# A change to a kernel

A Trainium2 kernel in Tile for eight cores. Each change is traced through the code before it is run; then its result is given, and at the end why.

## The inputs

From the reference program:

~~~python
D_MODEL = 2048
BATCH = 1
SEQ = 256
DEPTH = 1
CHUNK = 64
CONV_WIDTH = 1024
CONV_K = 3
HG_HEADS = 8
HG_DK = 128
HG_DV = 128
HG_WIDTH = HG_HEADS * HG_DK
HG_CHUNK = 16
ATT_HEADS = 8
ATT_DH = 128
ATT_WIDTH = ATT_HEADS * ATT_DH
ATT_LEFT_CHUNKS = 8
BAND = ATT_LEFT_CHUNKS + 1
MAX_REL_DIST = 256
D_FF = 4 * D_MODEL
PLE_DIM = 256
N_BRANCH = 3
EPS = 1e-6
LB_FLOOR = 1e-30
MASK_VALUE = -1e30
IN_COLS = 3 * CONV_WIDTH + 4 * HG_WIDTH + 3 * ATT_WIDTH + N_BRANCH * D_MODEL
kernel_name = "hybrid_gated_conv_hgrn2_chunkattn_encoder"
_drawn_inputs = setup_float32
def setup_float32(seed: int = 0) -> dict:
    key = jax.random.key(0)
    ks = jax.random.split(key, 20)
    f32 = jnp.float32
    def nrm(k, shape, scale):
        return jax.random.normal(k, shape, f32) * scale
    return {
        "x": nrm(ks[0], (BATCH, SEQ, D_MODEL), 1.0),
        "p": nrm(ks[1], (DEPTH, BATCH, SEQ, PLE_DIM), 1.0),
        "w_in": nrm(ks[2], (DEPTH, D_MODEL, IN_COLS), D_MODEL ** -0.5),
        "conv_w": nrm(ks[3], (DEPTH, CONV_K, CONV_WIDTH), CONV_K ** -0.5),
        "hg_lb_logits": nrm(ks[4], (DEPTH, HG_WIDTH), 0.5),
        "hg_norm_g": 1.0 + nrm(ks[5], (DEPTH, HG_DV), 0.02),
        "att_rel_bias": nrm(ks[6], (DEPTH, ATT_HEADS, 2 * MAX_REL_DIST + 1), 0.2),
        "w_branch": nrm(ks[7], (DEPTH, N_BRANCH, CONV_WIDTH, D_MODEL), CONV_WIDTH ** -0.5),
        "w_o": nrm(ks[8], (DEPTH, D_MODEL, D_MODEL), D_MODEL ** -0.5),
        "w_ff1": nrm(ks[9], (DEPTH, D_MODEL, D_FF), D_MODEL ** -0.5),
        "w_ff2": nrm(ks[10], (DEPTH, D_FF, D_MODEL), D_FF ** -0.5),
        "w_ple_in": nrm(ks[11], (DEPTH, PLE_DIM, D_MODEL), PLE_DIM ** -0.5),
        "w_ple_gate": nrm(ks[12], (DEPTH, D_MODEL, D_MODEL), D_MODEL ** -0.5),
        "g_mix": 1.0 + nrm(ks[13], (DEPTH, D_MODEL), 0.02),
        "g_ff": 1.0 + nrm(ks[14], (DEPTH, D_MODEL), 0.02),
        "g_ple": 1.0 + nrm(ks[15], (DEPTH, D_MODEL), 0.02),
        "g_final": 1.0 + nrm(ks[16], (D_MODEL,), 0.02),
    }
def setup_float32(seed=0):
    import zlib
    import numpy as np
    out = dict(_drawn_inputs(seed))
    spreads = {}
    factors = {'hg_norm_g': 8.0, 'att_rel_bias': 4.234, 'g_ff': 3.489, 'g_ple': 8.0, 'g_final': 2.904}
    for name, (base, spread) in spreads.items():
        noise = np.random.default_rng([zlib.crc32(name.encode()), seed]).standard_normal(out[name].shape)
        drawn = base * np.exp(spread * noise) if base else spread * noise
        out[name] = __import__('jax').numpy.asarray(drawn.astype(out[name].dtype))
    for name, factor in factors.items():
        out[name] = (out[name] * factor).astype(out[name].dtype)
    return out
def setup_inputs():
    return {k: jnp.asarray(v).astype(jnp.bfloat16) for k, v in setup_float32(0).items()}
~~~

## The kernel

This version passes the check below. Lines that stand in the diff are not repeated here, as marked.

~~~python
import ml_dtypes
import numpy as np
from concourse import bass, mybir
F32 = mybir.dt.float32
BF = mybir.dt.bfloat16
AF = mybir.ActivationFunctionType
OP = mybir.AluOpType
GROUPS = [list(range(8))]
EPS = 1e-6
LOG_FLOOR = float(np.log(np.float32(1e-30)))
def input_shard_spec():
    c = ("core_a", "core_b", "hbm")
    return {
# ... lines 14 to 20 stand in the diff
        "att_rel_bias": (None, c, None),
        "g_ff": (None, c),
        "g_ple": (None, c),
        "g_final": (c,),
    }
def _consts():
    s = np.arange(128)[:, None]
    t = np.arange(128)[None, :]
    blocks = [(s == t), np.ones((128, 128), bool)]
    for l in range(7):
        b = 1 << l
        blocks.append((s // (2 * b) == t // (2 * b)) & ((s // b) % 2 == 0) & ((t // b) % 2 == 1))
    blocks.append(s == t)
    blocks.append(s + t == 127)
    return np.concatenate([x.astype(ml_dtypes.bfloat16) for x in blocks], axis=1)
def kernel(tc, ins, outs):
    nc = tc.nc
    out = outs[0]
    pid = nc.sync.partition_id()
    PE, V, S, P = nc.tensor, nc.vector, nc.scalar, nc.gpsimd
    with (
        tc.sbuf_pool(name="keep", bufs=1) as kp,
        tc.sbuf_pool(name="wts", bufs=16) as wp,
        tc.sbuf_pool(name="tmp", bufs=2) as tp,
        tc.psum_pool(name="pmm", bufs=5) as pm,
        tc.psum_pool(name="paux", bufs=3) as pa,
    ):
        def keep(shape, dt, name, tag=None):
            return kp.tile(shape, dt, name=name, tag=tag or name)
        def mm_tile(shape, dt=F32):
            return pm.tile(shape, dt, name="mm", tag="mm")
# ... lines 52 to 77 stand in the diff
        def load_head(g):
            w = wtile()
            src = w_in[0, :, bass.ds(pid * 128 + g * 1024, 128)].rearrange("(k p) c -> p k c", p=128)
            nc.sync.dma_start(out=w[:].rearrange("p (k c) -> p k c", c=128), in_=src)
            return w[:].rearrange("p (k c) -> p k c", c=128)
        def load_cols(src):
            w = wtile()
# ... lines 85 to 91 stand in the diff
                inc = cc.remote_dma_broadcast_einops(dst, src, remote_sem=sem, repeat="R p f -> S p R f")
                cc.wait_inc(sem, inc, acquire=[dst])
            def gather1(dst, src):
# ... lines 95 to 132 stand in the diff
                    PE.matmul(ps[:], w[:, k, :], xT[:, k, :], start=k == 0, stop=k == 15)
                return ps
            def proj_N(w, name):
                v = keep([128, 2, 128], BF, name)
                ps = mm_tile([128, 2, 128])
                for t in range(2):
                    for k in range(16):
# ... lines 140 to 177 stand in the diff
            S.activation(az[:], ps_z[:], AF.Abs)
            S.activation(az[:], az[:], AF.Exp, scale=-1.0)
            S.activation(az[:], az[:], AF.Ln, bias=one1[:])
            V.scalar_tensor_tensor(out=ls[:], in0=ps_z[:], scalar=0.0, in1=az[:], op0=OP.min, op1=OP.subtract)
            V.tensor_tensor(lk[:], ls[:], ps_z[:], OP.subtract)
            kb = keep([128, 256], BF, "kb")
            S.activation(kb[:], lk[:], AF.Exp)
            lf = az
            S.activation(az[:], ls[:], AF.Abs, bias=nfl[:])
            S.activation(az[:], az[:], AF.Exp, scale=-1.0)
            S.activation(az[:], az[:], AF.Ln, bias=one1[:])
# ... lines 189 to 195 stand in the diff
            for l in range(8):
                b = 1 << l
                n = 256 // (2 * b)
                gv = Gc[:].rearrange("p (n b) -> p n b", b=2 * b)
                V.tensor_tensor(D[:, l, :].rearrange("p (n b) -> p n b", b=2 * b), gv, gv[:, :, b - 1:b].to_broadcast([128, n, 2 * b]), OP.subtract)
            V.scalar_tensor_tensor(out=D[:], in0=D[:], scalar=-1.0, in1=D[:], op0=OP.mult, op1=OP.min)
            EX = keep([128, 2, 8, 256], BF, "EX", "rA")
            E, X = EX[:, 0], EX[:, 1]
            S.activation(E, D[:], AF.Exp)
            for l in range(8):
                b = 1 << l
# ... lines 207 to 218 stand in the diff
            AM = keep([128, 2, 8, 128], BF, "AM", "rB")
            for t in range(2):
                Am = AM[:, t]
                for q4 in range(2):
                    psA = aux_tile([128, 4, 128])
                    for j in range(4):
                        l = q4 * 4 + j
                        if l < 7:
                            xx = X[:, l, t * 128:(t + 1) * 128]
                            PE.matmul(psA[:, j, :], xx, xx, start=True, stop=True)
                        else:
                            PE.matmul(psA[:, j, :], kb[:, t * 128:(t + 1) * 128], qb[:, t * 128:(t + 1) * 128], start=True, stop=True)
                    V.tensor_tensor(Am[:, q4 * 4:(q4 + 1) * 4, :], psA[:], mask[:, q4 * 4:(q4 + 1) * 4, :], OP.mult)
                V.tensor_tensor(Am[:, 0:4, :], Am[:, 0:4, :], Am[:, 4:8, :], OP.add)
                V.tensor_tensor(Am[:, 0:2, :], Am[:, 0:2, :], Am[:, 2:4, :], OP.add)
                A1 = keep([128, 128], BF, f"A{t}")
                V.tensor_tensor(A1[:], Am[:, 0, :], Am[:, 1, :], OP.add)
                As.append(A1)
            psx = aux_tile([128, 128])
# ... lines 238 to 243 stand in the diff
                n = 128 * (t + 1)
                pss = aux_tile([128, n])
                PE.matmul(pss[:], qT[:, t * 128:(t + 1) * 128], kT[:, 0:n], start=True, stop=False)
                if t == 1:
                    PE.matmul(pss[:, 0:128], BT[:, 128:256], anti, start=False, stop=False)
                PE.matmul(pss[:, n - 128:n], BT[:, 0:128], anti, start=False, stop=True)
                nm = tp.tile([128, 1], F32, name="nm")
                V.tensor_reduce(out=nm[:], in_=pss[:], axis=mybir.AxisListType.X, op=OP.max, negate=True)
                pe = tp.tile([128, 256], F32, name="pexp")
                S.activation(pe[:, 0:n], pss[:], AF.Exp, bias=nm[:], accum_out=sums[:, t:t + 1])
                ri = tp.tile([128, 1], F32, name="ri")
                V.reciprocal(ri[:], sums[:, t:t + 1])
                pn = keep([128, n], BF, f"pn{t}")
                V.tensor_scalar(out=pn[:], in0=pe[:, 0:n], scalar1=ri[:], scalar2=None, op0=OP.mult)
                Pn.append(pn)
            ppt = aux_tile([128, 3, 128], BF)
            PE.transpose(ppt[:, 0, :], Pn[0][:], ident[:])
            PE.transpose(ppt[:, 1, :], Pn[1][:, 0:128], ident[:])
            PE.transpose(ppt[:, 2, :], Pn[1][:, 128:256], ident[:])
            PT = keep([128, 3, 128], BF, "PT")
            V.tensor_copy(PT[:], ppt[:])
            psy = aux_tile([128, 256])
            PE.matmul(psy[:, 0:128], v2[:, 0, :], PT[:, 0, :], start=True, stop=True)
            PE.matmul(psy[:, 128:256], v2[:, 0, :], PT[:, 1, :], start=True, stop=False)
            PE.matmul(psy[:, 128:256], v2[:, 1, :], PT[:, 2, :], start=False, stop=True)
# ... lines 269 to 301 stand in the diff
            cv = keep([128, 256], F32, "cv")
# ... lines 303 to 355 stand in the diff
                m = keep([128, 256], BF, f"mg{t}")
                for cb in range(2):
                    acc = None
# ... lines 359 to 365 stand in the diff
                            acc = tb
                        elif n == 1:
                            a2 = tp.tile([128, 128], F32, name="a2")
                            V.tensor_tensor(a2[:], acc[:], tb[:], OP.add)
                            acc = a2
                        else:
                            V.tensor_tensor(m[:, cb * 128:(cb + 1) * 128], acc[:], tb[:], OP.add)
                mg.append(m)
                gather(mga[t][:], m[:])
            h1T = []
            for t in range(2):
                h1 = keep([128, 2, 128], F32, f"h1T{t}")
                hp = keep([128, 256], BF, f"hp{t}")
                sq = tp.tile([128, 2, 128], BF, name="sq")
                for cb in range(2):
# ... lines 381 to 387 stand in the diff
                V.tensor_tensor(sq[:], h1[:], h1[:], OP.mult)
                pss = aux_tile([128, 1])
                for cb in range(2):
                    PE.matmul(pss[:], sq[:, cb, :], ones[:, 0:1], start=cb == 0, stop=cb == 1)
                ssl = keep([128, 1], F32, f"ssl{t}")
# ... lines 393 to 416 stand in the diff
                    PE.transpose(ptp[:, kk, t, :], pt_in[:, t, kk * 128:(kk + 1) * 128], ident[:])
            pT = keep([128, 2, 256], BF, "pT")
            V.tensor_copy(pT[:], ptp[:].rearrange("p k t c -> p k (t c)"))
            pls = []
            for t in range(2):
                psp = aux_tile([128, 256])
# ... lines 423 to 454 stand in the diff
                V.tensor_tensor(sq[:], h2[:], h2[:], OP.mult)
                pss = aux_tile([128, 1])
                for cb in range(2):
                    PE.matmul(pss[:], sq[:, cb, :], ones[:, 0:1], start=cb == 0, stop=cb == 1)
                ssl = keep([128, 1], F32, f"ssl2{t}")
                V.tensor_copy(ssl[:], pss[:])
                gather1(ss2a[t][:], ssl[:])
                h2b = keep([128, 2, 128], BF, f"h2b{t}")
                V.tensor_copy(h2b[:], h2[:])
                psh = aux_tile([128, 256])
# ... lines 465 to 480 stand in the diff
                V.scalar_tensor_tensor(out=h3[:], in0=th[:], scalar=1.0, in1=pls[t][:], op0=OP.add, op1=OP.mult)
                V.tensor_tensor(h3[:], h3[:], h2n[:], OP.add)
                h3p = keep([128, 256], BF, f"h3p{t}")
                V.tensor_tensor(h3p[:], h3[:], gfin[:], OP.mult)
                gather(h3a[t][:], h3p[:])
# ... lines 486 to 495 stand in the diff
~~~

## The check

Each version is built for the chip and then run in the instruction-level simulator with its race detector on. The run must end, and the outputs must be finite and agree with the reference within bounds. A version can fail by a data race, a semaphore race, a deadlock, NaN or inf, wrong values, a read of memory that it has not written, or a refusal by the build. The simulator fills memory that was never written with NaN and refuses most reads of bytes that still belong to an earlier tile. Tile gives a tile its slot at its first write; tiles of one tag take their slots in the order in which the code first writes them, while other ready work may be reordered; a deadlock over slots is found when the kernel is built.

## Change 1, to the kernel above

~~~diff
--- before.py
+++ after.py
@@ -14,7 +14,7 @@
         "w_branch": (None, None, None, c),
         "w_o": (None, None, c),
         "w_ff1": (None, None, c),
-        "w_ff2": (None, None, c),
+        "w_ff2": (None, c, None),
         "w_ple_in": (None, None, c),
         "w_ple_gate": (None, None, c),
         "conv_w": (None, None, c),
@@ -52,26 +52,28 @@
         def aux_tile(shape, dt=F32):
             return pa.tile(shape, dt, name="aux", tag="aux")
         yga = [keep([128, 8, 256], BF, f"yga{i}") for i in range(3)]
-        mga = [keep([128, 8, 256], BF, f"mga{t}", f"rM{t}") for t in range(2)]
+        mga = [keep([128, 8, 256], BF, f"mga{t}") for t in range(2)]
         hga = [keep([128, 8, 256], BF, f"hga{t}") for t in range(2)]
         ssa = [keep([128, 8], F32, f"ssa{t}") for t in range(2)]
+        rcv = [keep([128, 8, 256], BF, f"rcv{t}") for t in range(2)]
         h2ga = [keep([128, 8, 256], BF, f"h2ga{t}") for t in range(2)]
         ss2a = [keep([128, 8], F32, f"ss2a{t}") for t in range(2)]
         h3a = [keep([128, 8, 256], BF, f"h3a{t}") for t in range(2)]
         ss3a = [keep([128, 8], F32, f"ss3a{t}") for t in range(2)]
-        shared1 = yga + mga + hga + ssa
+        shared = yga + mga + hga + ssa + rcv + h2ga + ss2a + h3a + ss3a
         cst_d = nc.inline_tensor(_consts(), name="consts")
+        S.preload_act_table_set("natural_log_exp_and_others")
+        xt = keep([128, 2, 2048], BF, "xt", "rA")
+        nc.sync.dma_start(out=xt[:, 0, :], in_=ins["x"][0, 0:128, :])
         ident = keep([128, 128], BF, "ident")
-        S.dma_start(out=ident[:], in_=cst_d[:, 0:128])
-        xtt = keep([128, 2, 2048], BF, "xt", "rA")
-        xt = [xtt[:, t, :] for t in range(2)]
-        xss = keep([128, 2, 2048], BF, "xs", "rB")
-        nc.sync.dma_start(out=xt[0], in_=ins["x"][0, 0:128, :])
-        S.dma_start(out=xt[1], in_=ins["x"][0, 128:256, :])
-        gm = keep([128, 16], BF, "gm")
-        P.dma_start(out=gm[:], in_=ins["g_mix"][0, :].rearrange("(k p) -> p k", p=128))
-        gmf = keep([128, 16], F32, "gmf")
-        V.tensor_copy(gmf[:], gm[:])
+        nc.sync.dma_start(out=ident[:], in_=cst_d[:, 0:128])
+        vecs = keep([24, 128], BF, "vecs")
+        nc.sync.dma_start(out=vecs[0:16, :], in_=ins["g_mix"][0, :].rearrange("(k p) -> k p", p=128))
+        nc.sync.dma_start(out=xt[:, 1, :], in_=ins["x"][0, 128:256, :])
+        nc.sync.dma_start(out=vecs[16:18, :], in_=ins["g_ff"][0, :].rearrange("(k p) -> k p", p=128))
+        nc.sync.dma_start(out=vecs[18:20, :], in_=ins["g_ple"][0, :].rearrange("(k p) -> k p", p=128))
+        nc.sync.dma_start(out=vecs[20:23, :], in_=ins["conv_w"][0, :, :])
+        nc.sync.dma_start(out=vecs[23:24, :], in_=ins["hg_norm_g"][0, :].rearrange("(o p) -> o p", o=1))
         w_in = ins["w_in"]
         def wtile():
             return wp.tile([128, 2048], BF, name="w", tag="w")
@@ -85,7 +87,64 @@
             v = w[:].rearrange("p (k c) -> p k c", c=256)
             nc.sync.dma_start(out=v, in_=src.rearrange("(k p) c -> p k c", p=128))
             return v
-        with tc.collective(replica_groups=GROUPS, shared_outs=[s[:] for s in shared1], sems=10) as cc:
+        eps = keep([128, 1], F32, "eps")
+        V.memset(eps[:], EPS)
+        nfl = keep([128, 1], F32, "nfl")
+        V.memset(nfl[:], -LOG_FLOOR)
+        one1 = keep([128, 1], F32, "one1")
+        V.memset(one1[:], 1.0)
+        ones_f = keep([128, 256], F32, "ones_f")
+        V.memset(ones_f[:], 1.0)
+        cst = keep([128, 10 * 128], BF, "cst")
+        ones = cst[:, 0:128]
+        anti = cst[:, 9 * 128:10 * 128]
+        mask = cst[:, 128:9 * 128].rearrange("p (l t) -> p l t", l=8)
+        BT = keep([128, 256], BF, "BT")
+        gfin = keep([128, 256], BF, "gfin")
+        wpi = keep([128, 2, 256], BF, "wpi")
+        pt_in = keep([128, 2, 256], BF, "pt_in")
+        xo = keep([128, 2, 256], BF, "xo")
+        W = {}
+        def load_gate(b):
+            base = 10240 + 2048 * b
+            wv = []
+            for hk in range(2):
+                w = wtile()
+                vv = w[:].rearrange("p (k c) -> p k c", c=256)
+                nc.sync.dma_start(out=vv, in_=w_in[0, hk * 1024:(hk + 1) * 1024, bass.ds(pid * 256 + base, 256)].rearrange("(k p) c -> p k c", p=128))
+                wv.append(vv)
+            W["gate", b] = wv
+        def load_all():
+            for n, g in (("hf", 4), ("hq", 3)):
+                W[n] = load_head(g)
+            nc.sync.dma_start(out=cst[:], in_=cst_d[:, 128:1408])
+            for n, g in (("hi", 5), ("hg", 6), ("aq", 7), ("ak", 8)):
+                W[n] = load_head(g)
+            rb_ap = ins["att_rel_bias"][0, 0, :]
+            nc.sync.dma_start(out=BT[:], in_=bass.AP(tensor=rb_ap.tensor, offset=rb_ap.offset + 129, ap=[[1, 128], [1, 256]]))
+            W["av"] = load_head(9)
+            load_gate(2)
+            for n, g in (("cc", 1), ("ch", 2), ("cb", 0)):
+                W[n] = load_head(g)
+            load_gate(1)
+            load_gate(0)
+            for b in (2, 1, 0):
+                W["br", b] = load_cols(ins["w_branch"][0, b, :, :])
+            W["o"] = [load_cols(ins["w_o"][0, i * 1024:(i + 1) * 1024, :]) for i in range(2)]
+            nc.sync.dma_start(out=xo[:], in_=ins["x"][0, :, bass.ds(pid * 256, 256)].rearrange("(t p) c -> p t c", p=128))
+            for q in range(4):
+                for kh in range(2):
+                    W["f1", q, kh] = load_cols(ins["w_ff1"][0, kh * 1024:(kh + 1) * 1024, q * 256:(q + 1) * 256])
+            for k in range(8):
+                w = wtile()
+                nc.sync.dma_start(out=w[:], in_=ins["w_ff2"][0, k * 128:(k + 1) * 128, :])
+                W["f2", k] = w
+            nc.sync.dma_start(out=wpi[:], in_=ins["w_ple_in"][0, :, :].rearrange("(k p) c -> p k c", p=128))
+            nc.sync.dma_start(out=pt_in[:], in_=ins["p"][0, 0, :, :].rearrange("(t p) c -> p t c", p=128))
+            nc.sync.dma_start(out=gfin[:], in_=ins["g_final"][:].rearrange("(o c) -> o c", o=1).to_broadcast([128, 256]))
+            W["pg"] = [load_cols(ins["w_ple_gate"][0, i * 1024:(i + 1) * 1024, :]) for i in range(2)]
+        SP, ACT = mybir.EngineType.SP, mybir.EngineType.Activation
+        with tc.manual_schedule(engines={SP, ACT}), tc.collective(replica_groups=GROUPS, shared_outs=[s[:] for s in shared], sems=19) as cc:
             sems = list(cc.sems)
             def gather(dst, src):
                 sem = sems.pop()
@@ -95,38 +154,42 @@
                 sem = sems.pop()
                 inc = cc.remote_dma_broadcast_einops(dst.rearrange("p (r f) -> p r f", f=1), src, remote_sem=sem, repeat="R p f -> S p R f")
                 cc.wait_inc(sem, inc, acquire=[dst])
-            cst = keep([128, 10 * 128], BF, "cst")
-            eps = keep([128, 1], F32, "eps")
-            V.memset(eps[:], EPS)
-            nfl = keep([128, 1], F32, "nfl")
-            V.memset(nfl[:], -LOG_FLOOR)
-            one1 = keep([128, 1], F32, "one1")
-            V.memset(one1[:], 1.0)
-            ones_f = keep([128, 256], F32, "ones_f")
-            P.memset(ones_f[:], 1.0)
-            jj = keep([128, 4096], BF, "junk", "rD")
-            junk, junk2 = jj[:, 0:1024], jj[:, 1024:2048]
-            xT = keep([128, 16, 256], BF, "xT", "rX")
+            load_all()
+            pv = aux_tile([128, 24], BF)
+            PE.transpose(pv[:], vecs[:], ident[0:24, 0:24])
+            vT = keep([128, 24], F32, "vT")
+            V.tensor_copy(vT[:], pv[:])
+            gmf, gff, gple, cw = vT[:, 0:16], vT[:, 16:18], vT[:, 18:20], vT[:, 20:23]
+            ngh = keep([128, 1], F32, "ngh")
+            V.tensor_scalar(out=ngh[:], in0=vT[:, 23:24], scalar1=0.5, scalar2=None, op0=OP.mult)
+            xT = keep([128, 16, 256], BF, "xT")
+            jj = keep([128, 2048], BF, "junk")
+            dgs = []
+            NA = 1152
             for t in range(2):
                 ss = tp.tile([128, 2], F32, name="ss")
-                S.activation(junk, xt[t][:, 0:1024], AF.Square, accum_out=ss[:, 0:1])
-                V.scalar_tensor_tensor(out=junk2, in0=xt[t][:, 1024:2048], scalar=1.0, in1=xt[t][:, 1024:2048], op0=OP.mult, op1=OP.mult, accum_out=ss[:, 1:2])
+                S.activation(jj[:, 0:NA], xt[:, t, 0:NA], AF.Square, accum_out=ss[:, 0:1])
+                V.scalar_tensor_tensor(out=jj[:, NA:], in0=xt[:, t, NA:], scalar=1.0, in1=xt[:, t, NA:], op0=OP.mult, op1=OP.mult, accum_out=ss[:, 1:2])
                 st = tp.tile([128, 1], F32, name="st")
                 V.tensor_tensor(st[:], ss[:, 0:1], ss[:, 1:2], OP.add)
                 S.activation(st[:], st[:], AF.Ln, bias=eps[:], scale=1.0 / 2048)
                 r = tp.tile([128, 1], F32, name="r")
                 S.activation(r[:], st[:], AF.Exp, scale=-0.5)
-                xs = xss[:, t, :]
-                V.tensor_scalar(out=xs, in0=xt[t], scalar1=r[:], scalar2=None, op0=OP.mult)
-                for h in range(2):
-                    pt = aux_tile([128, 8, 128], BF)
-                    for k in range(8):
-                        PE.transpose(pt[:, k, :], xs[:, (h * 8 + k) * 128:(h * 8 + k + 1) * 128], ident[:])
-                    if h == 0:
-                        V.tensor_tensor(xT[:, 0:8, t * 128:(t + 1) * 128], pt[:], gm[:, 0:8].unsqueeze(2).to_broadcast([128, 8, 128]), OP.mult)
+                dg = keep([128, 128], BF, f"dgx{t}")
+                V.tensor_scalar(out=dg[:], in0=ident[:], scalar1=r[:], scalar2=None, op0=OP.mult)
+                dgs.append(dg)
+            for t in range(2):
+                for q in range(4):
+                    pt = (mm_tile if q % 2 else aux_tile)([128, 4, 128])
+                    for k in range(4):
+                        c = q * 4 + k
+                        PE.matmul(pt[:, k, :], xt[:, t, c * 128:(c + 1) * 128], dgs[t][:], start=True, stop=True)
+                    if q in (0, 2) or (t, q) == (1, 1):
+                        V.tensor_tensor(xT[:, q * 4:(q + 1) * 4, t * 128:(t + 1) * 128], pt[:], gmf[:, q * 4:(q + 1) * 4].unsqueeze(2).to_broadcast([128, 4, 128]), OP.mult)
                     else:
-                        for k in range(8):
-                            S.activation(xT[:, 8 + k, t * 128:(t + 1) * 128], pt[:, k, :], AF.Copy, scale=gmf[:, 8 + k:9 + k])
+                        for k in range(4):
+                            c = q * 4 + k
+                            S.activation(xT[:, c, t * 128:(t + 1) * 128], pt[:, k, :], AF.Copy, scale=gmf[:, c:c + 1])
             def proj_T(w):
                 ps = mm_tile([128, 256])
                 for k in range(16):
@@ -140,38 +203,7 @@
                         PE.matmul(ps[:, t, :], xT[:, k, t * 128:(t + 1) * 128], w[:, k, :], start=k == 0, stop=k == 15)
                 S.copy(v[:], ps[:])
                 return v
-            w_hf = load_head(4)
-            S.dma_start(out=cst[:], in_=cst_d[:, 128:1408])
-            ones = cst[:, 0:128]
-            anti = cst[:, 9 * 128:10 * 128]
-            mask = cst[:, 128:9 * 128].rearrange("p (l t) -> p l t", l=8)
-            w_hq = load_head(3)
-            BT = keep([128, 256], BF, "BT")
-            rb = ins["att_rel_bias"]
-            rb_ap = rb[0, 0, :]
-            S.dma_start(out=BT[:], in_=bass.AP(tensor=rb_ap.tensor, offset=rb_ap.offset + 129, ap=[[1, 128], [1, 256]]))
-            V.memset(BT[0:64, 0:64], -1e30)
-            ng = keep([128, 1], BF, "ng")
-            S.dma_start(out=ng[:], in_=ins["hg_norm_g"][0, :].rearrange("(p o) -> p o", o=1))
-            ngh = keep([128, 1], F32, "ngh")
-            V.tensor_scalar(out=ngh[:], in0=ng[:], scalar1=0.5, scalar2=None, op0=OP.mult)
-            cw = keep([128, 3], BF, "cw")
-            S.dma_start(out=cw[:], in_=ins["conv_w"][0, :, :].rearrange("j c -> c j"))
-            gff = keep([128, 2], BF, "gff")
-            S.dma_start(out=gff[:], in_=ins["g_ff"][0, :].rearrange("(b p) -> p b", p=128))
-            gple = keep([128, 2], BF, "gple")
-            S.dma_start(out=gple[:], in_=ins["g_ple"][0, :].rearrange("(b p) -> p b", p=128))
-            gfin = keep([128, 256], BF, "gfin")
-            S.dma_start(out=gfin[:], in_=ins["g_final"][:].rearrange("(o c) -> o c", o=1).to_broadcast([128, 256]))
-            w_hi = load_head(5)
-            w_av = load_head(9)
-            w_aq = load_head(7)
-            w_ak = load_head(8)
-            w_hg = load_head(6)
-            w_cc = load_head(1)
-            w_ch = load_head(2)
-            w_cb = load_head(0)
-            ps_z = proj_T(w_hf)
+            ps_z = proj_T(W["hf"])
             az = keep([128, 256], F32, "az")
             ls = keep([128, 256], F32, "ls")
             lk = keep([128, 256], F32, "lk")
@@ -189,7 +221,7 @@
             V.scalar_tensor_tensor(out=lf[:], in0=ls[:], scalar=LOG_FLOOR, in1=az[:], op0=OP.max, op1=OP.add)
             Gc = keep([128, 256], F32, "Gc")
             V.tensor_tensor_scan(Gc[:], ones_f[:], lf[:], 0.0, OP.mult, OP.add)
-            ps_q = proj_T(w_hq)
+            ps_q = proj_T(W["hq"])
             qb = keep([128, 256], BF, "qb")
             S.copy(qb[:], ps_q[:])
             D = keep([128, 8, 256], F32, "D", "rD")
@@ -207,12 +239,14 @@
                 sp = lambda a: a.rearrange("p (n two b) -> p n two b", two=2, b=b)
                 for side, m in ((0, kb), (1, qb)):
                     V.tensor_tensor(sp(X[:, l, :])[:, :, side, :], sp(E[:, l, :])[:, :, side, :], sp(m[:])[:, :, side, :], OP.mult)
-            v = proj_N(w_hi, "v")
-            v2 = proj_N(w_av, "v2")
-            ps_aq = proj_T(w_aq)
+            v = proj_N(W["hi"], "v")
+            ps_hg = proj_T(W["hg"])
+            hgc = keep([128, 256], F32, "hgc")
+            S.copy(hgc[:], ps_hg[:])
+            ps_aq = proj_T(W["aq"])
             qT = keep([128, 256], BF, "qT")
             S.mul(qT[:], ps_aq[:], 128.0 ** -0.5)
-            ps_ak = proj_T(w_ak)
+            ps_ak = proj_T(W["ak"])
             kT = keep([128, 256], BF, "kT")
             S.copy(kT[:], ps_ak[:])
             As = []
@@ -238,6 +272,29 @@
             PE.matmul(psx[:], X[:, 7, 0:128], X[:, 7, 128:256], start=True, stop=True)
             Ax = keep([128, 128], BF, "Ax")
             S.copy(Ax[:], psx[:])
+            pso = aux_tile([128, 256])
+            PE.matmul(pso[:, 0:128], v[:, 0, :], As[0][:], start=True, stop=True)
+            PE.matmul(pso[:, 128:256], v[:, 1, :], As[1][:], start=True, stop=False)
+            PE.matmul(pso[:, 128:256], v[:, 0, :], Ax[:], start=False, stop=True)
+            oc = keep([128, 256], F32, "oc")
+            S.copy(oc[:], pso[:])
+            osq = keep([128, 256], BF, "osq")
+            V.tensor_tensor(osq[:], oc[:], oc[:], OP.mult)
+            psn = aux_tile([128, 256])
+            PE.matmul(psn[:], ones, osq[:], start=True, stop=True)
+            rs = keep([128, 256], F32, "rs")
+            S.activation(rs[:], psn[:], AF.Ln, bias=eps[:], scale=1.0 / 128)
+            S.activation(rs[:], rs[:], AF.Exp, scale=-0.5)
+            V.tensor_tensor(oc[:], oc[:], rs[:], OP.mult)
+            S.preload_act_table_set("exp_and_others")
+            thg = keep([128, 256], F32, "thg")
+            S.activation(thg[:], hgc[:], AF.Tanh, scale=0.5)
+            V.scalar_tensor_tensor(out=thg[:], in0=thg[:], scalar=1.0, in1=hgc[:], op0=OP.add, op1=OP.mult)
+            yhg = keep([128, 256], BF, "yhg")
+            V.scalar_tensor_tensor(out=yhg[:], in0=oc[:], scalar=ngh[:], in1=thg[:], op0=OP.mult, op1=OP.mult)
+            gather(yga[1][:], yhg[:])
+            V.memset(BT[0:64, 0:64], -1e30)
+            v2 = proj_N(W["av"], "v2")
             sums = keep([128, 2], F32, "sums")
             Pn = []
             for t in range(2):
@@ -269,33 +326,21 @@
             yatt = keep([128, 256], BF, "yatt")
             S.copy(yatt[:], psy[:])
             gather(yga[2][:], yatt[:])
-            ps_hg = proj_T(w_hg)
-            hgc = keep([128, 256], F32, "hgc")
-            S.copy(hgc[:], ps_hg[:])
-            pso = aux_tile([128, 256])
-            PE.matmul(pso[:, 0:128], v[:, 0, :], As[0][:], start=True, stop=True)
-            PE.matmul(pso[:, 128:256], v[:, 1, :], As[1][:], start=True, stop=False)
-            PE.matmul(pso[:, 128:256], v[:, 0, :], Ax[:], start=False, stop=True)
-            oc = keep([128, 256], F32, "oc")
-            S.copy(oc[:], pso[:])
-            osq = keep([128, 256], BF, "osq")
-            V.tensor_tensor(osq[:], oc[:], oc[:], OP.mult)
-            psn = aux_tile([128, 256])
-            PE.matmul(psn[:], ones, osq[:], start=True, stop=True)
-            rs = keep([128, 256], F32, "rs")
-            S.activation(rs[:], psn[:], AF.Ln, bias=eps[:], scale=1.0 / 128)
-            S.activation(rs[:], rs[:], AF.Exp, scale=-0.5)
-            V.tensor_tensor(oc[:], oc[:], rs[:], OP.mult)
-            thg = keep([128, 256], F32, "thg")
-            S.activation(thg[:], hgc[:], AF.Tanh, scale=0.5)
-            V.scalar_tensor_tensor(out=thg[:], in0=thg[:], scalar=1.0, in1=hgc[:], op0=OP.add, op1=OP.mult)
-            yhg = keep([128, 256], BF, "yhg")
-            V.scalar_tensor_tensor(out=yhg[:], in0=oc[:], scalar=ngh[:], in1=thg[:], op0=OP.mult, op1=OP.mult)
-            gather(yga[1][:], yhg[:])
-            ps_cc = proj_T(w_cc)
+            gates = {}
+            def do_gate(b):
+                for cb in range(2):
+                    ps = mm_tile([128, 256])
+                    for k in range(16):
+                        PE.matmul(ps[:], W["gate", b][k // 8][:, k % 8, cb * 128:(cb + 1) * 128], xT[:, k, :], start=k == 0, stop=k == 15)
+                    g = keep([128, 256], F32, f"gate{b}{cb}")
+                    S.activation(g[:], ps[:], AF.Tanh, scale=0.5)
+                    V.tensor_scalar(out=g[:], in0=g[:], scalar1=0.5, scalar2=0.5, op0=OP.mult, op1=OP.add)
+                    gates[b, cb] = g
+            do_gate(2)
+            ps_cc = proj_T(W["cc"])
             ccs = keep([128, 256], F32, "ccs")
             S.copy(ccs[:], ps_cc[:])
-            ps_ch = proj_T(w_ch)
+            ps_ch = proj_T(W["ch"])
             u = keep([128, 258], F32, "u")
             V.memset(u[:, 0:2], 0.0)
             V.tensor_tensor(u[:, 2:258], ccs[:], ps_ch[:], OP.mult)
@@ -303,53 +348,12 @@
             V.tensor_scalar(out=cv[:], in0=u[:, 0:256], scalar1=cw[:, 0:1], scalar2=None, op0=OP.mult)
             V.scalar_tensor_tensor(out=cv[:], in0=u[:, 1:257], scalar=cw[:, 1:2], in1=cv[:], op0=OP.mult, op1=OP.add)
             V.scalar_tensor_tensor(out=cv[:], in0=u[:, 2:258], scalar=cw[:, 2:3], in1=cv[:], op0=OP.mult, op1=OP.add)
-            ps_cb = proj_T(w_cb)
+            ps_cb = proj_T(W["cb"])
             ycv = keep([128, 256], BF, "ycv")
             V.tensor_tensor(ycv[:], cv[:], ps_cb[:], OP.mult)
             gather(yga[0][:], ycv[:])
-            gates = {}
-            for b in range(3):
-                base = 10240 + 2048 * b
-                wv = []
-                for hk in range(2):
-                    w = wtile()
-                    vv = w[:].rearrange("p (k c) -> p k c", c=256)
-                    nc.sync.dma_start(out=vv, in_=w_in[0, hk * 1024:(hk + 1) * 1024, bass.ds(pid * 256 + base, 256)].rearrange("(k p) c -> p k c", p=128))
-                    wv.append(vv)
-                for cb in range(2):
-                    ps = mm_tile([128, 256])
-                    for k in range(16):
-                        PE.matmul(ps[:], wv[k // 8][:, k % 8, cb * 128:(cb + 1) * 128], xT[:, k, :], start=k == 0, stop=k == 15)
-                    g = keep([128, 256], F32, f"gate{b}{cb}")
-                    S.activation(g[:], ps[:], AF.Tanh, scale=0.5)
-                    V.tensor_scalar(out=g[:], in0=g[:], scalar1=0.5, scalar2=0.5, op0=OP.mult, op1=OP.add)
-                    gates[b, cb] = g
-            wbr = {}
-            for b in (2, 1, 0):
-                wbr[b] = load_cols(ins["w_branch"][0, b, :, :])
-            wo = [load_cols(ins["w_o"][0, i * 1024:(i + 1) * 1024, :]) for i in range(2)]
-            xo = keep([128, 2, 256], BF, "xo")
-            nc.sync.dma_start(out=xo[:], in_=ins["x"][0, :, bass.ds(pid * 256, 256)].rearrange("(t p) c -> p t c", p=128))
-            wf1 = []
-            for fb in range(8):
-                w = wtile()
-                vv = w[:].rearrange("p (k c) -> p k c", c=128)
-                nc.sync.dma_start(out=vv, in_=ins["w_ff1"][0, :, fb * 128:(fb + 1) * 128].rearrange("(k p) c -> p k c", p=128))
-                wf1.append(vv)
-            wf2 = {}
-            for i in range(2):
-                for a in range(4):
-                    w = wtile()
-                    vv = w[:].rearrange("p (r f c) -> p r f c", r=2, c=256)
-                    for r in range(2):
-                        rr = a * 2 + r
-                        nc.sync.dma_start(out=vv[:, r], in_=ins["w_ff2"][0, rr * 1024 + i * 512:rr * 1024 + (i + 1) * 512, :].rearrange("(f p) c -> p f c", p=128))
-                    wf2[i, a] = vv
-            wpg = [load_cols(ins["w_ple_gate"][0, i * 1024:(i + 1) * 1024, :]) for i in range(2)]
-            wpi = keep([128, 2, 256], BF, "wpi")
-            nc.sync.dma_start(out=wpi[:], in_=ins["w_ple_in"][0, :, :].rearrange("(k p) c -> p k c", p=128))
-            pt_in = keep([128, 2, 256], BF, "pt_in")
-            nc.sync.dma_start(out=pt_in[:], in_=ins["p"][0, 0, :, :].rearrange("(t p) c -> p t c", p=128))
+            do_gate(1)
+            do_gate(0)
             mg = []
             for t in range(2):
                 tt = slice(t * 128, (t + 1) * 128)
@@ -359,7 +363,7 @@
                     for n, b in enumerate((2, 1, 0)):
                         ps = mm_tile([128, 128])
                         for k in range(8):
-                            PE.matmul(ps[:], wbr[b][:, k, cb * 128:(cb + 1) * 128], yga[b][:, k, tt], start=k == 0, stop=k == 7)
+                            PE.matmul(ps[:], W["br", b][:, k, cb * 128:(cb + 1) * 128], yga[b][:, k, tt], start=k == 0, stop=k == 7)
                         tb = tp.tile([128, 128], F32, name="tb")
                         V.tensor_tensor(tb[:], ps[:], gates[b, cb][:, tt], OP.mult)
                         if n == 0:
@@ -381,7 +385,7 @@
                     ps = mm_tile([128, 128])
                     PE.matmul(ps[:], xo[:, t, cb * 128:(cb + 1) * 128], ident[:], start=True, stop=False)
                     for k in range(16):
-                        PE.matmul(ps[:], wo[k // 8][:, k % 8, cb * 128:(cb + 1) * 128], mga[t][:, k // 2, (k % 2) * 128:(k % 2 + 1) * 128], start=False, stop=k == 15)
+                        PE.matmul(ps[:], W["o"][k // 8][:, k % 8, cb * 128:(cb + 1) * 128], mga[t][:, k // 2, (k % 2) * 128:(k % 2 + 1) * 128], start=False, stop=k == 15)
                     V.tensor_scalar(out=hp[:, cb * 128:(cb + 1) * 128], in0=ps[:], scalar1=gff[:, cb:cb + 1], scalar2=None, op0=OP.mult)
                     S.copy(h1[:, cb, :], ps[:])
                 gather(hga[t][:], hp[:])
@@ -393,24 +397,19 @@
                 V.tensor_copy(ssl[:], pss[:])
                 gather1(ssa[t][:], ssl[:])
                 h1T.append(h1)
-            aga = [
-                [keep([128, 8, 512], BF, "aga00", "rX"), keep([128, 8, 512], BF, "aga01", "rD")],
-                [keep([128, 8, 512], BF, "aga10", "rA"), keep([128, 8, 512], BF, "aga11", "rB")],
-            ]
-            shared2 = aga[0] + aga[1] + h2ga + ss2a + h3a + ss3a
-        with tc.collective(replica_groups=GROUPS, shared_outs=[s[:] for s in shared2], sems=16) as cc:
-            sems = list(cc.sems)
-            for t in range(2):
+            acts = []
+            for t in range(2):
+                at = keep([128, 8, 128], BF, f"act{t}")
                 for i in range(2):
                     ps = mm_tile([128, 4, 128])
                     for f in range(4):
+                        q, c = (i * 4 + f) // 2, (f % 2) * 128
                         for k in range(16):
-                            PE.matmul(ps[:, f, :], wf1[i * 4 + f][:, k, :], hga[t][:, k // 2, (k % 2) * 128:(k % 2 + 1) * 128], start=k == 0, stop=k == 15)
-                    ap = keep([128, 512], BF, f"ap{t}{i}")
-                    rl = tp.tile([128, 512], F32, name="rl")
-                    S.activation(rl[:], ps[:].rearrange("p f c -> p (f c)"), AF.Relu)
-                    V.tensor_tensor(ap[:], rl[:], rl[:], OP.mult)
-                    gather(aga[t][i][:], ap[:])
+                            PE.matmul(ps[:, f, :], W["f1", q, k // 8][:, k % 8, c:c + 128], hga[t][:, k // 2, (k % 2) * 128:(k % 2 + 1) * 128], start=k == 0, stop=k == 15)
+                    rl = tp.tile([128, 4, 128], F32, name="rl")
+                    S.activation(rl[:], ps[:], AF.Relu)
+                    V.tensor_tensor(at[:, i * 4:(i + 1) * 4, :], rl[:], rl[:], OP.mult)
+                acts.append(at)
             ptp = aux_tile([128, 2, 2, 128], BF)
             for kk in range(2):
                 for t in range(2):
@@ -423,32 +422,34 @@
                 for kk in range(2):
                     PE.matmul(psp[:], pT[:, kk, t * 128:(t + 1) * 128], wpi[:, kk, :], start=kk == 0, stop=kk == 1)
                 pl = keep([128, 256], F32, f"pls{t}")
-                S.mul(pl[:], psp[:], 0.5)
+                V.tensor_scalar(out=pl[:], in0=psp[:], scalar1=0.5, scalar2=None, op0=OP.mult)
                 pls.append(pl)
             for t in range(2):
-                sst = tp.tile([128, 1], F32, name="sst")
-                V.tensor_reduce(out=sst[:], in_=ssa[t][:], axis=mybir.AxisListType.X, op=OP.add)
-                dg = tp.tile([128, 128], F32, name="dg")
-                V.tensor_scalar(out=dg[:], in0=ident[:], scalar1=sst[:], scalar2=None, op0=OP.mult)
-                psR = aux_tile([128, 128])
-                PE.matmul(psR[:], ones_f[:, 0:128], dg[:], start=True, stop=True)
-                R2 = keep([128, 128], F32, f"R2{t}")
-                V.tensor_scalar(out=R2[:], in0=psR[:], scalar1=1.0 / 2048, scalar2=EPS, op0=OP.mult, op1=OP.add)
+                R2 = tp.tile([128, 1], F32, name="R2")
+                V.tensor_reduce(out=R2[:], in_=ssa[t][:], axis=mybir.AxisListType.X, op=OP.add)
+                V.tensor_scalar(out=R2[:], in0=R2[:], scalar1=1.0 / 2048, scalar2=EPS, op0=OP.mult, op1=OP.add)
                 V.reciprocal(R2[:], R2[:])
-                pcs = [mm_tile([128, 128]) for _ in range(2)]
-                for i in range(2):
-                    for a in range(4):
-                        for r in range(2):
-                            for f in range(4):
-                                first = (i, a, r, f) == (0, 0, 0, 0)
-                                last = (i, a, r, f) == (1, 3, 1, 3)
-                                for cb in range(2):
-                                    PE.matmul(pcs[cb][:], wf2[i, a][:, r, f, cb * 128:(cb + 1) * 128], aga[t][i][:, a * 2 + r, f * 128:(f + 1) * 128], start=first, stop=last)
+                snd = keep([128, 4, 512], BF, f"snd{t}")
+                for c in range(4):
+                    ps = mm_tile([128, 512])
+                    for k in range(8):
+                        PE.matmul(ps[:], acts[t][:, k, :], W["f2", k][:, c * 512:(c + 1) * 512], start=k == 0, stop=k == 7)
+                    if c % 2:
+                        V.tensor_scalar(out=snd[:, c, :], in0=ps[:], scalar1=R2[:], scalar2=None, op0=OP.mult)
+                    else:
+                        S.activation(snd[:, c, :], ps[:], AF.Copy, scale=R2[:])
+                sem = sems.pop()
+                inc = cc.remote_dma_broadcast_einops(rcv[t][:], snd[:].rearrange("p c f -> p (c f)"), remote_sem=sem, rearrange="R p (S f) -> S p R f")
+                cc.wait_inc(sem, inc, acquire=[rcv[t][:]])
+            for t in range(2):
+                pcs = mm_tile([128, 2, 128])
+                for cb in range(2):
+                    for r in range(8):
+                        PE.matmul(pcs[:, cb, :], rcv[t][:, r, cb * 128:(cb + 1) * 128], ident[:], start=r == 0, stop=r == 7)
                 h2 = keep([128, 2, 128], F32, f"h2T{t}")
                 h2p = keep([128, 256], BF, f"h2p{t}")
-                for cb in range(2):
-                    V.tensor_tensor(h2[:, cb, :], pcs[cb][:], R2[:], OP.mult)
-                    V.tensor_tensor(h2[:, cb, :], h2[:, cb, :], h1T[t][:, cb, :], OP.add)
+                V.tensor_tensor(h2[:], pcs[:], h1T[t][:], OP.add)
+                for cb in range(2):
                     V.tensor_scalar(out=h2p[:, cb * 128:(cb + 1) * 128], in0=h2[:, cb, :], scalar1=gple[:, cb:cb + 1], scalar2=None, op0=OP.mult)
                 gather(h2ga[t][:], h2p[:])
                 sq = tp.tile([128, 2, 128], BF, name="sq")
@@ -465,16 +466,18 @@
                 for cb in range(2):
                     PE.matmul(psh[:, cb * 128:(cb + 1) * 128], h2b[:, cb, :], ident[:], start=True, stop=True)
                 h2n = keep([128, 256], F32, f"h2n{t}")
-                S.copy(h2n[:], psh[:])
+                V.tensor_copy(h2n[:], psh[:])
                 s2 = tp.tile([128, 1], F32, name="s2")
                 V.tensor_reduce(out=s2[:], in_=ss2a[t][:], axis=mybir.AxisListType.X, op=OP.add)
+                S.preload_act_table_set("natural_log_exp_and_others")
                 S.activation(s2[:], s2[:], AF.Ln, bias=eps[:], scale=1.0 / 2048)
                 S.activation(s2[:], s2[:], AF.Exp, scale=-0.5)
                 hr = tp.tile([128, 1], F32, name="hr")
                 V.tensor_scalar(out=hr[:], in0=s2[:], scalar1=0.5, scalar2=None, op0=OP.mult)
+                S.preload_act_table_set("exp_and_others")
                 psg = mm_tile([128, 256])
                 for k in range(16):
-                    PE.matmul(psg[:], h2ga[t][:, k // 2, (k % 2) * 128:(k % 2 + 1) * 128], wpg[k // 8][:, k % 8, :], start=k == 0, stop=k == 15)
+                    PE.matmul(psg[:], h2ga[t][:, k // 2, (k % 2) * 128:(k % 2 + 1) * 128], W["pg"][k // 8][:, k % 8, :], start=k == 0, stop=k == 15)
                 th = tp.tile([128, 256], F32, name="th")
                 S.activation(th[:], psg[:], AF.Tanh, scale=hr[:])
                 h3 = keep([128, 256], F32, f"h3{t}")
@@ -486,10 +489,11 @@
                 ssl3 = keep([128, 1], F32, f"ssl3{t}")
                 S.activation(th[:], h3[:], AF.Square, accum_out=ssl3[:])
                 gather1(ss3a[t][:], ssl3[:])
+                S.preload_act_table_set("natural_log_exp_and_others")
                 s3 = tp.tile([128, 1], F32, name="s3")
                 V.tensor_reduce(out=s3[:], in_=ss3a[t][:], axis=mybir.AxisListType.X, op=OP.add)
                 S.activation(s3[:], s3[:], AF.Ln, bias=eps[:], scale=1.0 / 2048)
                 S.activation(s3[:], s3[:], AF.Exp, scale=-0.5)
-                ot = keep([128, 2048], BF, f"ot{t}", f"rM{t}")
+                ot = keep([128, 2048], BF, f"ot{t}")
                 V.tensor_scalar(out=ot[:], in0=h3a[t][:].rearrange("p r f -> p (r f)"), scalar1=s3[:], scalar2=None, op0=OP.mult)
                 nc.sync.dma_start(out=out[0, t * 128:(t + 1) * 128, :], in_=ot[:])
~~~

### Trace

1. The diff, hunk by hunk.
   - `w_ff2` is sharded by rows instead of columns.
   - `mga` loses tag `rM{t}`. `rcv` (2 tiles) is new. One `shared` list replaces two. `xt` stays on `rA`, and `xss` on `rB` goes. The vectors go to `vecs`.
   - `load_all` lists every weight load on SP. One collective has `sems=19`, with a manual schedule for SP and ACT.
   - `xT` and `junk` get their own tags. `dgx{t}` diagonals replace the scaled copy and the transposes.
   - The heads, the HGRN output, the attention and the gates are reordered and read `W[...]`.
   - `aga`, `ap` and the second collective go. `act{t}`, `snd{t}` and a scatter into `rcv` come in.
   - The tail gains table preloads, moves a few copies to VectorE, and takes `ot{t}` off `rM{t}`.

2. Do the 19 semaphores suffice? `sems.pop()` runs for `yga` 3, `mga` 2, `hga` 2, `ssa` 2, `rcv` 2, `h2ga` 2, `ss2a` 2, `h3a` 2 and `ss3a` 2. That is 19, so every exchange has its own.

3. Do the new row shards of `w_ff2` match? Each core holds [1024, 2048], and `W["f2", k]` takes rows k*128 to k*128+127.
   - For i=0, f=0, `q, c` gives (0, 0). For i=0, f=3 it gives (1, 128). For i=1, f=3 it gives (3, 128). So block i*4+f comes from local column block i*4+f of `w_ff1`.
   - `at[:, i*4:(i+1)*4, :]` stores it under the same index, and k runs over those eight blocks. The contraction agrees.

4. Is `R2` on the right axis? `ps` is [128 tokens, 512], and `ssa[t]` has tokens on its partitions. A [128, 1] scalar per token is therefore right, and squared ReLU allows the factor to be applied afterwards.
   - `snd` flattened is 2048 columns, S=8 times f=256, which fills `rcv` as R=8 by 256.
   - The sum against `ident` transposes [token, column] into [column, token], the layout of `h1T`.

5. Do the two groups in `pcs` disturb one another? Each covers 128 fp32 columns of one 2 KiB bank. For cb=0, r runs 0 to 7 and finishes; then cb=1 starts with `start=r == 0`. The Trainium skill's PSUM page says that a first matmul clears the written-bits of the bank and leaves data alone, so the finished group survives. The four single matmuls in each `pt` survive for the same reason.

6. Are the new `vecs` rows complete? Rows 0 to 15 are `g_mix`, 16 to 17 `g_ff`, 18 to 19 `g_ple`, 20 to 22 `conv_w` and 23 `hg_norm_g`: all 24 are written before `PE.transpose(pv[:], vecs[:], ident[0:24, 0:24])`. The output is bf16 with an even count of 24, at unit step. `vT` slices cover the same indices.

7. Can SP jam? Loads 1 to 16 fill `wts`: seven heads, gate 2 (two), three heads, gates 1 and 0 (four). Load 17, `W["br", 2]`, needs `hf` released; load 32, the third `f2` tile, needs `br` 2 released by the merge, which waits for the `yga` exchanges. If SP had to issue those exchanges after `load_all()`, this would be a cycle. The printed lines do not name the issuing engine of `remote_dma_broadcast_einops`, so no cycle is established.

8. The diagonal `dg` is bf16, so each token's r is rounded by up to about 0.2 to 0.4 percent. `PE.matmul(pt...)` accumulates to fp32 and `xT` is bf16 already. That is a small common scale per token, and no evident wrong value.

9. Does the SBUF still hold everything? The growth is large: `rcv` 8192, `snd` 8192, `act` 4096, and `ot` 8192 now that it no longer shares `rM`. `junk` adds 4096 off `rD`. Against this, `rB` falls by 4096, `ap` 4096, `R2` 1024 and `dg` 1024 leave. A full sum is due, in bytes per partition. Without `offset=`, tiles share slots only under one tag, and `keep` uses `tag or name`.
   - Shared: 13 tiles × 4096, plus six of 32: 53440.
   - `rA` 8192, `xT` 8192, `D` 8192, `junk` 4096, `AM` 4096: 32768.
   - `ident` 256, `vecs` 256, `cst` 2560, `BT` 512, `gfin` 512, `wpi`, `pt_in`, `xo` and `ones_f` 1024 each, `dgx` 512: 8704.
   - `az`, `ls`, `lk` 3072, `kb` 512, `Gc` 1024, `qb` 512, `v`, `v2` 1024, `hgc` 1024, `qT`, `kT` 1024, `A0`, `A1`, `Ax` 768, `oc`, `rs`, `thg` 3072, `osq`, `yhg` 1024: 13056.
   - `pn` 768, `PT` 768, `yatt` 512, gates 6144, `ccs` 1024, `u` 1032, `cv` 1024, `ycv` 512: 11784.
   - `mg` 1024, `h1T` 2048, `hp` 1024, `act` 4096, `pT` 1024, `pls` 2048, `snd` 8192, `h2T` 2048, `h2p` 1024, `h2b` 1024, `h2n` 2048, `h3` 2048, `h3p` 1024, `ot` 8192: 36864.
   - `keep` total: 156616, leaving out [128, 1] scalars, `sums` and `vT`.
   - `wts`: 16 × 4096 = 65536.
   - `tmp`, two slots each: `pexp` 2048, `tb` 1024, `a2` 1024, `sq` 1024, `rl` 4096, `th` 2048: 11264.
   - Together 233416.

10. What is the limit? The Trainium skill's SBUF page gives 224 KiB active per partition, 229376 bytes, and about 208 KiB, 212992 bytes, after the descriptor scratch. The total is 20424 above the usable size and 4040 above even the physical size.
    - Check against the passing version: undoing the net growth of about 23296 leaves about 210120, just under 212992. The same counting therefore fits the version that builds.
    - Could a pool end early? All pools open in one `with` at the top, and `keep` has `bufs=1`, so each tag holds a slot of its own. Nothing printed makes `ot`, `snd` or `rcv` share with a dead buffer.

11. Weighing. The exchange arithmetic, the shards, the PSUM groups and the semaphore count close. The SP order stays open on an unseen line. The space overrun rests on printed shapes and tags, holds on every schedule, and would be met while the kernel is built, before anything runs. The forecast is a refusal for lack of SBUF; the main doubt is whether the allocator can reuse a released tag's bytes for another tag.

Verdict before the run: the build refuses it (chance of passing: 17 in 100).

### Result

The version was refused by the build.

~~~text
ValueError: Not enough space for pool "wts" with 64 kb per partition, max_allocated=0 in MemoryType.SB. There was 54.4375 kb per partition left
Pool allocated at kernel.py:52
~~~

## Trying a fix

Steps 9 and 10 found this fault: "wts" asks for 65536 bytes and 55744 remain beside `keep`. That is 9792 short; `tmp` raises the gap to about 21600. `snd`, `act`, `ot` and `junk` can share slots with local tiles.

~~~diff
--- before.py
+++ after.py
@@ -164,5 +164,5 @@
             V.tensor_scalar(out=ngh[:], in0=vT[:, 23:24], scalar1=0.5, scalar2=None, op0=OP.mult)
             xT = keep([128, 16, 256], BF, "xT")
-            jj = keep([128, 2048], BF, "junk")
+            jj = keep([128, 2048], BF, "junk", "rD")
             dgs = []
             NA = 1152
@@ -400,5 +400,5 @@
             acts = []
             for t in range(2):
-                at = keep([128, 8, 128], BF, f"act{t}")
+                at = keep([128, 8, 128], BF, f"act{t}", ("rB", "xT")[t])
                 for i in range(2):
                     ps = mm_tile([128, 4, 128])
@@ -430,5 +430,5 @@
                 V.tensor_scalar(out=R2[:], in0=R2[:], scalar1=1.0 / 2048, scalar2=EPS, op0=OP.mult, op1=OP.add)
                 V.reciprocal(R2[:], R2[:])
-                snd = keep([128, 4, 512], BF, f"snd{t}")
+                snd = keep([128, 4, 512], BF, f"snd{t}", ("rA", "rD")[t])
                 for c in range(4):
                     ps = mm_tile([128, 512])
@@ -495,5 +495,5 @@
                 S.activation(s3[:], s3[:], AF.Ln, bias=eps[:], scale=1.0 / 2048)
                 S.activation(s3[:], s3[:], AF.Exp, scale=-0.5)
-                ot = keep([128, 2048], BF, f"ot{t}")
+                ot = keep([128, 2048], BF, f"ot{t}", ("rB", "xT")[t])
                 V.tensor_scalar(out=ot[:], in0=h3a[t][:].rearrange("p r f -> p (r f)"), scalar1=s3[:], scalar2=None, op0=OP.mult)
                 nc.sync.dma_start(out=out[0, t * 128:(t + 1) * 128, :], in_=ot[:])
~~~

The tags save 4096 for `junk`, 4096 for `act`, 8192 for `snd` and 8192 for `ot`: 24576 against about 21600, so roughly 2900 bytes stay free. Every predecessor in a slot is local, and its last use precedes the new first write in program order. No sent tile's slot is rewritten. The open risks are faults the space error hid: the order on SP across `load_all()`, and the 19 semaphores in one collective. Chance of passing: 77 in 100.

The patched version passed the check.

The run confirms that sharing the slots makes the pools fit, and that neither the order on SP nor the 19 semaphores fails the check; the patched version was not run on a chip. The patch cures the fault for the check. The new tags add waits for the last use of the earlier tiles, which the code places well before. The exchange and the row shards stay as changed. No hunk was tested alone.

## Why change 1 failed

The SBUF pools together may not exceed what the build can place: the message shows the refusal, and the size, about 208 KiB per partition, comes from the Trainium skill's SBUF page. In a pool with `bufs=1`, without `offset=`, each tag holds a slot of its own. Before the change `rM{t}` served both `mga` and `ot`, `junk` shared `rD` with `D`, and `aga` reused `rX`, `rD`, `rA` and `rB`. The change gives `mga`, `ot` and `junk` slots of their own, and adds `rcv`, `snd` and `act` under new tags. That outgrows what it takes away, so `keep` leaves too little for `wts`.

On a chip. The build refuses this version, so no program exists and nothing reaches a chip.

The trace in hindsight. The forecast was right, for the right cause. Steps 9 and 10 decided it: 156616, 233416, 20424, 4040 and 210120 all recount, small tiles aside.

Step 7 is false: "load 32, the third `f2` tile, needs `br` 2 released". With 16 slots, load 32 follows load 16, the last gate tile; load 33, the fourth `f2` tile, follows `br` 2.

Step 7 left the exchange issuer open for want of a printed line. The patched version keeps that load order and passed, so it causes no build deadlock. The doubt in step 11, whether the allocator reuses a released tag's bytes for another tag, is settled: it did not. The bf16 `dg` of step 8 also stands in the patched version. The run showed no second fault.

To carry over. When a change takes tiles off shared tags or adds tags, without `offset=`, sum every tag's largest tile times its `bufs`, over all the pools open together, against about 212992 bytes per partition.
